# A change to a kernel

A Trainium2 kernel in raw Bass. Each change is traced through the code before it is run; then its result is given, and at the end why.

## The inputs

From the reference program:

~~~python
D_MODEL = 1024
BATCH = 1
SEQ = 256
DEPTH = 1
GRID_W = 64
CTX_LEN = 256
RMS_EPS = 1e-6
N_MOD = 6
NA_HEADS = 8
NA_HEAD_DIM = 64
NA_WIDTH = NA_HEADS * NA_HEAD_DIM
WIN_ROWS = 8
WIN_COLS = 16
NA_QCB = 16
NA_KCB = 32
HG_HEADS = 4
HG_DK = 128
HG_DV = 128
HG_KEY_WIDTH = HG_HEADS * HG_DK
HG_WIDTH = HG_HEADS * HG_DV
HG_CHUNK = 64
GQA_Q_HEADS = 8
GQA_KV_HEADS = 2
GQA_HEAD_DIM = 64
GQA_Q_WIDTH = GQA_Q_HEADS * GQA_HEAD_DIM
GQA_KV_WIDTH = GQA_KV_HEADS * GQA_HEAD_DIM
GQA_BLOCK = 128
ROPE_THETA = 10000.0
N_BRANCHES = 3
BRANCH_W = 512
N_GROUPS = 4
EXPERTS_PER_GROUP = 4
N_EXPERTS = N_GROUPS * EXPERTS_PER_GROUP
TOP_K = 2
EXPERT_HIDDEN = 512
IN_SPLITS = (NA_WIDTH, NA_WIDTH, NA_WIDTH,
             HG_KEY_WIDTH, HG_KEY_WIDTH, HG_KEY_WIDTH, HG_WIDTH, HG_WIDTH,
             GQA_Q_WIDTH, GQA_KV_WIDTH, GQA_KV_WIDTH,
             D_MODEL, D_MODEL, D_MODEL)
kernel_name = 'hybrid_na_hgrn2_gqa_hmoe_dit'
_drawn_inputs = setup_inputs
def setup_inputs(seed: int = 0) -> dict:
    key = jax.random.key(seed)
    ks = iter(jax.random.split(key, 32))
    d = D_MODEL
    def nrm(shape, s):
        return jax.random.normal(next(ks), shape, jnp.float32) * s
    return {
        'x': nrm((BATCH, SEQ, d), 1.0),
        'c': nrm((BATCH, d), 1.0),
        'ctx': nrm((BATCH, CTX_LEN, d), 1.0),
        'c_ctx': nrm((d,), 1.0),
        'w_ada': nrm((DEPTH, d, N_MOD * d), 0.5 * d ** -0.5),
        'b_ada': nrm((DEPTH, N_MOD * d), 0.02),
        'g_mix': 1.0 + nrm((DEPTH, d), 0.1),
        'g_ffn': 1.0 + nrm((DEPTH, d), 0.1),
        'w_in': nrm((DEPTH, d, IN_COLS), d ** -0.5),
        'na_rpb': nrm((DEPTH, NA_HEADS, 2 * WIN_ROWS - 1, 2 * WIN_COLS - 1), 0.1),
        'hg_lb_logits': nrm((DEPTH, 2, HG_KEY_WIDTH), 1.0),
        'hg_norm_g': 1.0 + nrm((DEPTH, HG_DV), 0.1),
        'gqa_qnorm_g': 1.0 + nrm((DEPTH, GQA_HEAD_DIM), 0.1),
        'gqa_knorm_g': 1.0 + nrm((DEPTH, GQA_HEAD_DIM), 0.1),
        'w_branch': nrm((DEPTH, N_BRANCHES, BRANCH_W, d), BRANCH_W ** -0.5),
        'w_out': nrm((DEPTH, d, d), d ** -0.5),
        'w_group_router': nrm((DEPTH, d, N_GROUPS), d ** -0.5),
        'b_group_router': nrm((DEPTH, N_GROUPS), 0.01),
        'w_expert_router': nrm((DEPTH, d, N_EXPERTS), d ** -0.5),
        'b_expert_router': nrm((DEPTH, N_EXPERTS), 0.01),
        'w_exp_gate': nrm((DEPTH, N_EXPERTS, d, EXPERT_HIDDEN), d ** -0.5),
        'w_exp_up': nrm((DEPTH, N_EXPERTS, d, EXPERT_HIDDEN), d ** -0.5),
        'w_exp_down': nrm((DEPTH, N_EXPERTS, EXPERT_HIDDEN, d), EXPERT_HIDDEN ** -0.5),
        'g_final': 1.0 + nrm((d,), 0.1),
    }
def setup_inputs(seed=0):
    import zlib
    import numpy as np
    out = dict(_drawn_inputs(seed))
    spreads = {}
    factors = {'b_ada': 3.642,
     'g_mix': 2.972,
     'na_rpb': 8.0,
     'hg_norm_g': 4.031,
     'gqa_qnorm_g': 8.0,
     'gqa_knorm_g': 8.0,
     'b_group_router': 53.874,
     'b_expert_router': 64.0,
     'g_ffn': 4.481}
    for name, (base, spread) in spreads.items():
        noise = np.random.default_rng([zlib.crc32(name.encode()), seed]).standard_normal(out[name].shape)
        drawn = base * np.exp(spread * noise) if base else spread * noise
        out[name] = jnp.asarray(drawn.astype(out[name].dtype))
    for name, factor in factors.items():
        out[name] = (out[name] * factor).astype(out[name].dtype)
    return out
~~~

## The kernel

This version passes the check below. Parts that the changes do not touch are left out, as marked.

~~~python
import numpy as np
import concourse.bass as bass
from concourse import mybir
from concourse.alu_op_type import AluOpType as ALU
from contextlib import ExitStack
F32 = mybir.dt.float32
I32 = mybir.dt.int32
I8 = mybir.dt.int8
ACT = mybir.ActivationFunctionType
AX = mybir.AxisListType
P = 128
D = 1024
KD = D // P
L = 256
NT = L // P
GRID = 64
ROWS = L // GRID
WR, WC = 8, 16
HD = 64
NH = 8
HGH = 4
NE = 16
NG = 4
EPG = NE // NG
# ... lines 25 to 27 left out
CAP = 64
PAIRS = NE // 2
MAXPASS = L // CAP
EPS = 1e-6
# ... lines 32 to 34 left out
ROUTES = NG + NE
FRONT = ["ada0", "ada2", "ff", "ada1", "ada3", "fb", "hq", "hg", "hi", "nk", "nq", "nv", "gq", "gkv"]
# ... lines 37 to 39 left out
FSLOTS = 3
SLOTS = 10
SLOT = 4096
RING = ((3, 4), (5, 6), (7, 1), (8, 9), (2, 0))
LAST = PAIRS - 1
# ... lines 45 to 47 left out
GROUPS = ["ada0", "ada2", "ada1", "ada3", "ff"] + FRONT[5:]
# ... lines 49 to 52 left out
def group_fills(name):
    if name[:3] == "ada":
        n = 1
    elif name in ("ff", "fb", "hi", "nk", "nv"):
        n = 4
    elif name[:2] in ("br",):
        n = 4
# ... lines 60 to 66 stand in the diff
def fill_no(name, i=0):
    return [f[:2] for f in FILLS].index((name, i))
# ... lines 69 to 84 left out
SHARED = [("ada", g) for g in (0, 2, 1, 3)] + [("kc", i) for i in range(4)]
# ... lines 86 to 89 left out
for _i in range(STEPS + 1):
    SHARED += [("ada", g) for g in ada_in_step(_i - 1)]
    if _i == 2 * 4:
# ... lines 93 to 111 stand in the diff
            if len(dims) == 2:
                v = v.rearrange("p (a b) -> p a b", b=dims[1])
            if len(dims) == 3:
                v = v.rearrange("p (a b c) -> p a b c", b=dims[1], c=dims[2])
            return v
        slot = [at(i * SLOT, SLOT) for i in range(9)]
        A0 = FSLOTS * SLOT
# ... lines 119 to 122 left out
        X = at(A0 + 7168, 8, L)
# ... lines 124 to 142 left out
        C0 = F0 + 8192
        rstd_row = at(C0, 512)
        QR = at(C0 + 1024, 4, L)
        row5 = at(C0 + 1024, D)
        v_hg = at(C0 + 2048, 4, 512)
# ... lines 148 to 154 stand in the diff
        h_sb = at(C0, KD, P)
# ... lines 156 to 162 stand in the diff
        row2 = at(C0 + 7168, D)
        bT = at(C0 + 8192, 4, L)
# ... lines 165 to 167 left out
        gq = at(C0 + 10240, NT, 512)
        gqT = at(C0 + 11264, 4, L)
# ... lines 170 to 176 stand in the diff
        pos = [E0]
        def keep(n, *dims):
            v = at(pos[0], *dims) if dims else at(pos[0], n)
            pos[0] += n
            assert pos[0] <= TOTAL, pos[0]
            return v
        small = keep(SMALL)
# ... lines 184 to 190 stand in the diff
        lower, span = keep(8), keep(8)
        lb_e, lb_p = keep(8), keep(8)
# ... lines 193 to 195 left out
        nmax = keep(32)
        sums = keep(32)
# ... lines 198 to 208 stand in the diff
        member, comb, posm = keep(32, NT, NE), keep(32, NT, NE), keep(32, NT, NE)
        count, over = keep(1), keep(3)
        passes_f = keep(1)
        slot_of, slot_ok = keep(32, NT, NE), keep(4)
# ... lines 213 to 218 stand in the diff
        passes = ctx.enter_context(nc.sbuf_tensor("passes", [1, 1], I32))
        def sem(name):
            return ctx.enter_context(nc.semaphore(name))
        x_in = [sem("x_in0"), sem("x_in1")]
        c_in, small_in, bias_in, masks_in, xnat_in, glast_in = [sem(n) for n in (
            "c_in", "small_in", "bias_in", "masks_in", "xnat_in", "glast_in")]
        w_in_ = [sem(f"weights_in{i}") for i in range(SLOTS)]
        w_used = sem("weights_used")
        fill_ready = sem("fill_ready")
        out_by = {"act": sem("fill_out_act"), "dve": sem("fill_out_dve")}
        shared_ready, shared_out = sem("shared_ready"), sem("shared_out")
        masks_ready = sem("masks_ready")
        sq_ready, rms_ready, rms_root, c_ready = sem("sq_ready"), sem("rms_ready"), sem("rms_root"), sem("c_ready")
        h_ready = sem("h_ready")
        ones_set = sem("ones_set")
        lb_in, lb_ready = sem("lb_in"), sem("lb_ready")
        silu_hg = sem("silu_hg")
        kc_ready = sem("kc_ready")
        xy_ready = sem("xy_ready")
        o_sq, o_root, b_ready = sem("o_sq"), sem("o_root"), sem("b_ready")
        g_sum, g_root, g_rec, gqa_ready = sem("g_sum"), sem("g_root"), sem("g_rec"), sem("gqa_ready")
        g_tab = sem("g_tab")
        scores_ready, max_ready, exp_ready = sem("scores_ready"), sem("max_ready"), sem("exp_ready")
        norm_ready, pv_ready, pv_out = sem("norm_ready"), sem("pv_ready"), sem("pv_out")
# ... lines 243 to 248 stand in the diff
        cut_ready = sem("cut_for_gather")
        weighted, turn_ready, cutT_ready = sem("weighted_slots"), sem("slots_turned"), sem("cut_for_scatter")
        last_down_in = [sem("last_down_in0"), sem("last_down_in1")]
        y_stored, y_in = sem("y_stored"), [sem(f"y_in{i}") for i in range(2 * NT)]
        gather_ready, h_out = sem("gather_ready"), sem("h_out")
        gate_ready, up_ready, silu_ready = sem("gate_ready"), sem("up_ready"), sem("silu_ready")
# ... lines 255 to 261 stand in the diff
        block = ctx.enter_context(nc.Block())
# ... lines 263 to 338 left out
            def link(ins):
                steps[0] += 1
                ins.then_inc(p_step, 1)
                pool.wait_ge(p_step, steps[0])
# ... lines 343 to 348 left out
                pool.tensor_tensor(c_, sm("cos"), gn, ALU.mult)
                last = pool.tensor_tensor(s_, sm("sin"), gs, ALU.mult)
# ... lines 351 to 382 left out
        def _(act):
# ... lines 384 to 447 left out
            for i in range(STEPS):
                for e in range(2):
# ... lines 450 to 452 left out
                    act.activation(probs[:, e, :], score[e][:, :], ACT.Exp, bias=nmax[:, 2 * i + e:2 * i + e + 1],
                                   accum_out=sums[:, 2 * i + e:2 * i + e + 1]).then_inc(exp_ready, 1)
                for n in FILLER_AT[i]:
                    fill(n)
                if i == G_STEP:
                    act.wait_ge(g_sum, 1)
                    act.activation(g_ms, g_ms, ACT.Sqrt, bias=sm("eps"), scale=1.0 / HD).then_inc(g_root, 1)
            act.wait_ge(out_by["act"], emptied(GATE_FILLS)[1])
            for b in range(3):
                act.activation(gates[:, b * KD:(b + 1) * KD, :], gates[:, b * KD:(b + 1) * KD, :],
# ... lines 463 to 475 stand in the diff
            act.activation(r_d, r_d, ACT.Exp).then_inc(gexp_out, 1)
            def pair(n):
                act.wait_ge(gate_ready, n + 1)
                act.wait_ge(he_ready, n)
                act.activation(sl, banks[2][:, :], ACT.Silu).then_inc(silu_ready, 1)
                act.wait_ge(turned, n + 1)
                act.wait_ge(down_ready, 2 * n)
                act.activation(heT, banks[6][:, :].rearrange("p (a b) -> p a b", b=P), ACT.Copy).then_inc(heT_ready, 1)
            for n in range(PAIRS):
                if n:
                    act.wait_ge(y_out, 2 * n)
                    act.dma_start(d["y_rows"][(n - 1) * P:n * P, :], y_sb).then_inc(y_stored, 16)
# ... lines 488 to 512 stand in the diff
        def _(pe):
# ... lines 514 to 517 left out
            def fill(n, ks=range(KD)):
# ... lines 519 to 561 left out
                elif name[:3] == "out":
                    for k in range(KD):
                        if name == "out0" and i == 0 and k % 2 == 0:
                            pe.wait_ge(out_by["dve"], 8 + k // 2 + 1)
# ... lines 566 to 572 stand in the diff
                if n >= 2:
                    pe.wait_ge(shared_out, n - 1)
                return shared[n % 2]
# ... lines 576 to 742 left out
            for b in range(3):
                if b == 0:
                    pe.wait_ge(pv_out, 2)
                elif b == 1:
                    pe.wait_ge(b_ready, 1)
                else:
# ... lines 749 to 790 stand in the diff
                    pe.wait_ge(h_out, 2 * n)
                for i in halves:
                    for c in range(4):
# ... lines 794 to 818 stand in the diff
            def turn_hidden(n):
# ... lines 820 to 836 left out
            def scatter(n):
                pe.wait_ge(cutT_ready, n - (LAST - 1))
# ... lines 839 to 843 left out
            gather(0, S_now[0])
# ... lines 845 to 860 stand in the diff
                    down(n, RING[(3 * n + 2) % 5])
# ... lines 862 to 866 left out
            n_pass = pe.value_load(passes[0:1, 0:1], min_val=1, max_val=MAXPASS)
# ... lines 868 to 884 left out
        def _(dve):
            steps = [0]
            def link(ins):
                steps[0] += 1
                ins.then_inc(v_step, 1)
                dve.wait_ge(v_step, steps[0])
            def shared_wait(n):
                dve.wait_ge(shared_ready, n + 1)
                return shared[n % 2]
# ... lines 894 to 1031 left out
            dve.scalar_tensor_tensor(out=bT, in0=o_sb, scalar=sm("hg_g"), in1=bT, op0=ALU.mult, op1=ALU.mult)\
# ... lines 1033 to 1088 left out
            values_out(3)
            dve.wait_ge(shared_out, shared_no("ada", 11) + 1)
# ... lines 1091 to 1096 stand in the diff
                dve.wait_ge(fill_ready, n + 1)
                if i == 0:
# ... lines 1099 to 1103 left out
                    dve.tensor_tensor(y, ps, g, ALU.mult).then_inc(dve_out, 1)
                else:
# ... lines 1106 to 1154 stand in the diff
            link(dve.tensor_reduce(r_m2, r_em, AX.X, ALU.max))
            dve.tensor_tensor(r_d, r_m2, r_m1, ALU.subtract).then_inc(gexp_in, 1)
            first_best(oh2, r_em, r_m2, sm("rank"), r_et, r_sm, NE)
            dve.tensor_tensor(member, oh1, oh2, ALU.add).then_inc(member_ready, 1)
            def choices():
                for j, oh in enumerate((oh1, oh2)):
                    link(dve.tensor_tensor(r_et, oh, slot_of, ALU.mult))
# ... lines 1162 to 1168 stand in the diff
                dve.tensor_copy(slot_rows[:, :], slot_at).then_inc(rows_ready, 1)
                link(dve.tensor_tensor(slot_w[:, 0:NT], slot_ok[:, 0:NT], r_w1, ALU.mult))
                link(dve.tensor_tensor(slot_w[:, NT:2 * NT], slot_ok[:, NT:2 * NT], r_w2, ALU.mult))
            def weights():
                dve.wait_ge(gexp_out, 2)
                link(dve.tensor_reduce(r_gs, r_eg, AX.X, ALU.add))
                link(dve.tensor_scalar(r_w1, r_d, 1.0, None, ALU.add))
                link(dve.tensor_tensor(r_w1, r_w1, r_gs, ALU.mult))
                link(dve.reciprocal(r_w1, r_w1))
                link(dve.tensor_tensor(r_w2, r_w1, r_d, ALU.mult))
            def weighted_choices():
                dve.tensor_tensor(oh1, oh1, wide(r_w1, NE), ALU.mult)
# ... lines 1181 to 1199 stand in the diff
                iota = slots_iota.unsqueeze(1).unsqueeze(1).broadcast_to([P, NT, 2, CAP])
                dve.tensor_tensor(dst.rearrange("p t (e c) -> p t e c", c=CAP), iota, experts_of(posm, j),
                                  ALU.is_equal).then_inc(cut_ready, 1)
            def weigh(src, n, j):
                dve.wait_ge(cut_ready, n + 1)
                dve.tensor_tensor(SW_now.rearrange("p t (e c) -> p t e c", c=CAP),
# ... lines 1206 to 1224 stand in the diff
                dve.wait_ge(turned, n)
                dve.tensor_tensor(he, sl, banks[3][:, :], ALU.mult).then_inc(he_ready, 1)
# ... lines 1227 to 1232 stand in the diff
                        dve.wait_ge(scat_ready, 4 * (n - LAST) + (2 * i + t + 1))
                        y = x_nat[:, t, 512 * i:512 * i + 512]
                        ins = dve.tensor_tensor(y, y, banks[(0, 1, 7, 2)[2 * i + t]][:, :], ALU.add)
                        ins.then_inc(scat_out, 1)
            def experts_out(n):
                if isinstance(n, int):
                    dve.wait_ge(y_stored, 16 * n)
                for i in range(2):
                    dve.wait_ge(down_ready, 2 * n + (i + 1))
                    cols = slice(512 * i, 512 * i + 512)
                    dve.tensor_tensor(y_sb[:, cols], banks[4 + i][:, :], row5[:, cols], ALU.mult).then_inc(y_out, 1)
            def gathered_back():
                for q in range(2 * NT):
                    dve.wait_ge(y_in[q], 16)
                    if q >= NT:
                        dve.drain()
                    t = q % NT
# ... lines 1250 to 1261 stand in the diff
            gated(0)
            for n in range(1, LAST + 1):
# ... lines 1264 to 1266 left out
                if n + 1 < PAIRS:
                    select(S_now[(n + 1) % 2], n + 1)
                else:
# ... lines 1270 to 1280 stand in the diff
                    dve.tensor_scalar(posm, posm, -float(CAP), None, ALU.add)
                    dve.drain()
                    with dve.Fori(0, PAIRS) as j:
# ... lines 1284 to 1287 left out
                        turned_out(n)
# ... lines 1289 to 1314 stand in the diff
    SMALL += int(np.prod(_dims))
def columns(v):
    return v.reshape(-1, P).T
def shape_constants():
    f = np.float32
    i = np.arange(P)
    rank = np.arange(NE, 0, -1, dtype=f)
    t = np.arange(L)
    pos = np.stack([t // GRID, t % GRID], axis=-1).astype(f)
    n_freq = HD // 4
    inv = np.power(f(10000.0), -np.arange(n_freq, dtype=f) / f(n_freq)).astype(f)
    ang = (pos[:, :, None] * inv).astype(f)
    cos = np.concatenate([np.cos(ang)] * 2, axis=-1).reshape(NT, P, HD).transpose(1, 0, 2)
# ... lines 1328 to 1339 stand in the diff
    out = np.zeros((P, 2 * (LEVELS - 1), P), np.float32)
# ... lines 1341 to 1412 left out
        "router_b": np.tile(np.concatenate([a["b_group_router"][0], a["b_expert_router"][0]]), (P, 1)),
# ... lines 1414 to 1426 left out
        "g_last": np.tile(a["g_final"], (P, 1)),
# ... lines 1428 to 1436 left out
~~~

## The check

Each version is built for the chip and then run in the instruction-level simulator with its race detector on. The run must end, and the outputs must be finite and agree with the reference within bounds. A version can fail by a data race, a semaphore race, a deadlock, NaN or inf, wrong values, a read of memory that it has not written, or a refusal by the build. The simulator fills memory that was never written with NaN and refuses most reads of bytes that still belong to an earlier tile.

## Change 1, to the kernel above

~~~diff
--- before.py
+++ after.py
@@ -60,7 +60,8 @@
     else:
         n = 2
     return [(name, i, "dve" if name[:2] in ("br", "ou") else "act") for i in range(n)]
-FILLS = [f for g in GROUPS for f in group_fills(g)]
+FILLS = [f for g in GROUPS if g[:3] != "out" for f in group_fills(g)]
+FILLS += [(f"out{i}", t, "dve") for t in range(NT) for i in range(2)]
 PBANKS = 3
 BANK_OF = [5 if f[0] == "ada1" else 6 if f[0] == "ada3" else n % PBANKS for n, f in enumerate(FILLS)]
 ROW_GROUPS = (4, 5, 10, 11)
@@ -93,19 +94,19 @@
         SHARED += [("gqT", 0), ("gqT", 1), ("gkT", 0)]
     if _i < STEPS:
         SHARED += [("pT", 2 * _i), ("pT", 2 * _i + 1)]
-SHARED += [("fT", i) for i in range(4)] + [("rT", 0)]
 def shared_no(name, i=0):
     return SHARED.index((name, i))
 def build(nc, d):
     ctx = ExitStack()
     with ctx:
-        TOTAL = 55360
+        TOTAL = 55520
         sb = ctx.enter_context(nc.sbuf_tensor("sb", [P, TOTAL], F32))
         banks = [ctx.enter_context(nc.psum_tensor(f"bank{i}", [P, 512], F32)) for i in range(8)]
         proj = banks[0:3]
         shared = banks[3:5]
         score = banks[5:7]
         pv_bank = banks[7]
+        route_bank = (banks[7], banks[6])
         def at(start, *dims):
             n = int(np.prod(dims))
             v = sb[:, start:start + n]
@@ -148,7 +149,6 @@
         x_nat = at(C0 + 2048, NT, D)
         AT = at(C0 + 4096, 6, 512)
         yT = at(C0 + 4096, KD, L)
-        fT = yT
         g_sq = at(C0 + 4096, 1536)
         g_rot = at(C0 + 5632, NT, 512)
         k_rot = at(C0 + 6656, NT, 128)
@@ -156,7 +156,6 @@
         g_last = at(C0 + 4096, D)
         he = at(C0 + 5120, EH)
         sl = at(C0 + 5632, EH)
-        logits_sb = at(C0 + 6144, L)
         heT = at(C0 + 6656, KH, P)
         y_sb = at(C0 + 7168, D)
         S0 = at(C0 + 7168, 8, P)
@@ -170,7 +169,7 @@
         cT = gqT
         gkT = at(C0 + 12288, 512)
         S_now = [at(C0 + 12288 + 256 * i, NT, P) for i in range(2)]
-        normed, xg, sq_out = at(0, NT, D), at(2048, NT, 512), at(A0, 2048)
+        normed, xg, sq_out = at(0, NT, D), at(2048, NT, 512), (at(3072, 1024), slot[8][:, 0:1024])
         y_back = at(2 * SLOT, 2 * NT, D)
         E0 = C0 + 12800
         consts = {}
@@ -184,7 +183,7 @@
         def sm(name):
             o, dims = SM[name]
             return small[:, o:o + int(np.prod(dims))] if len(dims) == 1 else at(E0 + o, *dims)
-        ident, ones, below, slots_iota = sm("ident"), sm("ones"), sm("below"), sm("iota")
+        ident, ones, slots_iota = sm("ident"), sm("ones"), sm("iota")
         cvec = keep(KD * 32, KD, 32)
         mod = keep(96, 48, 2)
         A_mix, A_ffn = keep(16, KD, 2), keep(8)
@@ -198,11 +197,11 @@
         stat = keep(8)
         zeros = at(C0 + 512, 256)
         ones_now = at(C0 + 768, P)
-        r_g, r_e = keep(8, NT, NG), keep(32, NT, NE)
         r_all = keep(2 * ROUTES, NT, ROUTES)
-        first_sum = keep(16)
         r_gm, r_gs, r_sm = keep(2), keep(2), keep(2)
         r_m1, r_m2, r_w1, r_w2, r_d = keep(2), keep(2), keep(2), keep(2), keep(2)
+        r_shift, r_const = keep(KD * ROUTES, KD, ROUTES), keep(ROUTES)
+        x1_part, x1_bias = keep(4), keep(2)
         r_t, r_sel, r_eg = keep(8, NT, NG), keep(8, NT, NG), keep(8, NT, NG)
         r_em, r_et = keep(32, NT, NE), keep(32, NT, NE)
         oh1, oh2 = keep(32, NT, NE), keep(32, NT, NE)
@@ -213,6 +212,8 @@
         slot_at, slot_w = keep(4), keep(4)
         xn = keep(NT * D, NT, D)
         SW_now, ST_now = keep(NT * P, NT, P), keep(NT * P, NT, P)
+        xT = [[at(C0 + 6144, 4, P), at(C0 + 6656, 4, P)],
+              [at(C0 + 12288, 4, P), sb[:, pos[0] - 2 * NT * P:pos[0]].rearrange("p (a b) -> p a b", b=P)]]
         fin_part, fin_bias = keep(4), keep(2)
         slot_rows = ctx.enter_context(nc.sbuf_tensor("slot_rows", [P, 2 * NT], I32))
         masks = ctx.enter_context(nc.sbuf_tensor("masks", [P, 2 * (LEVELS - 1), P], I8))
@@ -243,6 +244,10 @@
         sig_gates = sem("sig_gates")
         brow_in = sem("brow_in")
         x1_ready, x1_sum, x1_root, xn_ready = sem("x1_ready"), sem("x1_sum"), sem("x1_root"), sem("xn_ready")
+        x1_bias_ready, x1_rec = sem("x1_bias_ready"), sem("x1_rec")
+        xT_ready = sem("xT_ready")
+        xT_out = {"act": sem("xT_out_act"), "dve": sem("xT_out_dve")}
+        shift_ready, shift_sum, const_ready = sem("shift_ready"), sem("shift_sum"), sem("const_ready")
         router_ready, gexp_in, gexp_out = sem("router_ready"), sem("gexp_in"), sem("gexp_out")
         member_ready, pos_ready, passes_ready = sem("member_ready"), sem("pos_ready"), sem("passes_ready")
         choice_ready, rows_ready = sem("choice_ready"), sem("rows_ready")
@@ -255,7 +260,8 @@
         he_ready, turned, heT_ready = sem("he_ready"), sem("hidden_turned"), sem("heT_ready")
         down_ready, y_out = sem("down_ready"), sem("y_out")
         scat_ready, scat_out = sem("scat_ready"), sem("scat_out")
-        part_sum, sum_ready, fin_root, fin_rec = sem("part_sum"), sem("sum_ready"), sem("fin_root"), sem("fin_rec")
+        part_sum, fin_bias_ready, fin_root, fin_rec = [sem(n) for n in ("part_sum", "fin_bias_ready", "fin_root", "fin_rec")]
+        later_passes = sem("later_passes")
         xg_ready, stored = sem("xg_ready"), sem("stored")
         fin_by = {"act": sem("fin_ready_act"), "dve": sem("fin_ready_dve")}
         v_step, p_step, a_step = sem("vector_step"), sem("pool_step"), sem("scalar_step")
@@ -463,13 +469,27 @@
                                ACT.Sigmoid).then_inc(sig_gates, 1)
             act.activation(stat[:, 4:5], sm("eps"), ACT.Sqrt)
             for t in range(NT):
-                act.wait_ge(x1_ready, NT + t + 1)
-                act.activation(xn[:, t, :], x_nat[:, t, :], ACT.Square, accum_out=stat[:, t:t + 1]).then_inc(x1_sum, 1)
-            act.wait_ge(x1_sum, NT)
-            act.activation(stat[:, 0:NT], stat[:, 0:NT], ACT.Sqrt, bias=sm("eps"), scale=1.0 / D).then_inc(x1_root, 1)
-            act.wait_ge(router_ready, 1)
+                for i in range(2):
+                    u = 2 * t + i
+                    cols = slice(512 * i, 512 * i + 512)
+                    if u == 3:
+                        act.wait_ge(xT_ready, 3)
+                        act.activation(xT[1][0].rearrange("p a b -> p (a b)"), shared[0][:, :], ACT.Copy)\
+                           .then_inc(xT_out["act"], 1)
+                    act.wait_ge(x1_ready, u + 1)
+                    act.activation(xn[:, t, cols], x_nat[:, t, cols], ACT.Square, accum_out=x1_part[:, u:u + 1])\
+                       .then_inc(x1_sum, 1)
+                    act.wait_ge(x1_sum, u + 1)
+                    if i == 0:
+                        act.activation(x1_bias[:, t:t + 1], x1_part[:, u:u + 1], ACT.Identity, bias=sm("eps"),
+                                       scale=1.0 / D).then_inc(x1_bias_ready, 1)
+                act.wait_ge(x1_bias_ready, t + 1)
+                act.activation(stat[:, t:t + 1], x1_part[:, u:u + 1], ACT.Sqrt, bias=x1_bias[:, t:t + 1],
+                               scale=1.0 / D).then_inc(x1_root, 1)
+            act.wait_ge(x1_rec, NT)
+            act.activation(xn[:, 1, :], x_nat[:, 1, :], ACT.Copy, scale=stat[:, 1:2]).then_inc(xn_ready, 1)
+            act.wait_ge(router_ready, NT)
             act.dma_start(g_last, d["g_last"]).then_inc(glast_in, 16)
-            act.activation(logits_sb, pv_bank[:, 0:L], ACT.Copy).then_inc(a_step, 1)
             act.wait_ge(gexp_in, 1)
             act.activation(r_eg, r_eg, ACT.Exp).then_inc(gexp_out, 1)
             act.wait_ge(gexp_in, 2)
@@ -488,25 +508,36 @@
                 pair(n)
             act.wait_ge(passes_ready, 2)
             n_pass = act.value_load(passes[0:1, 0:1], min_val=1, max_val=MAXPASS)
+            def squares(t, i):
+                u = 2 * i + t
+                return act.activation(sq_out[i][:, 512 * t:512 * t + 512], x_nat[:, t, 512 * i:512 * i + 512], ACT.Square,
+                                      accum_out=fin_part[:, u:u + 1])
             act.activation(stat[:, 5:6], sm("eps"), ACT.Sqrt)
+            for t in range(NT):
+                act.wait_ge(scat_out, t + 1)
+                squares(t, 0).then_inc(part_sum, 1)
             with act.If(n_pass > 1):
                 with act.Fori(1, n_pass) as p:
                     with act.Fori(0, PAIRS) as j:
                         pair(p * PAIRS + j)
-            for i in range(2):
+                act.wait_ge(later_passes, 1)
+                act.drain()
                 for t in range(NT):
-                    act.wait_ge(sum_ready, 2 * i + t + 1)
-                    u = 2 * i + t
-                    act.activation(sq_out[:, 512 * u:512 * u + 512], x_nat[:, t, 512 * i:512 * i + 512], ACT.Square,
-                                   accum_out=fin_part[:, u:u + 1]).then_inc(part_sum, 1)
-                    if i == 1:
-                        act.wait_ge(part_sum, u + 1)
-                        act.wait_ge(fin_rec, t + 1)
-                        act.activation(stat[:, 2 + t:3 + t], fin_part[:, u:u + 1], ACT.Sqrt, bias=fin_bias[:, t:t + 1],
-                                       scale=1.0 / D).then_inc(fin_root, 1)
+                    squares(t, 0)
+                act.drain()
+            act.wait_ge(part_sum, NT)
+            act.activation(fin_bias, fin_part[:, 0:NT], ACT.Identity, bias=sm("eps"), scale=1.0 / D)\
+               .then_inc(fin_bias_ready, 1)
+            for t in range(NT):
+                act.wait_ge(scat_out, NT + t + 1)
+                squares(t, 1).then_inc(part_sum, 1)
+                act.wait_ge(part_sum, NT + t + 1)
+                act.wait_ge(fin_bias_ready, 1)
+                act.activation(stat[:, 2 + t:3 + t], fin_part[:, NT + t:NT + t + 1], ACT.Sqrt, bias=fin_bias[:, t:t + 1],
+                               scale=1.0 / D).then_inc(fin_root, 1)
             for t in range(NT):
                 act.wait_ge(xg_ready, t + 1)
-                act.wait_ge(fin_rec, NT + t + 1)
+                act.wait_ge(fin_rec, t + 1)
                 act.activation(normed[:, t, 0:512], xg[:, t, :], ACT.Copy, scale=stat[:, 2 + t:3 + t])\
                    .then_inc(fin_by["act"], 1)
         @block.tensor
@@ -566,7 +597,7 @@
                         ins = pe.matmul(ps[:, :], yT[:, k, i * P:(i + 1) * P], w[:, k * 512:(k + 1) * 512],
                                         start=(k == 0), stop=(k == KD - 1))
                 ins.then_inc(fill_ready, 1)
-                if n + 1 == len(FILLS) or FILLS[n + 1][0] != name:
+                if name not in [f[0] for f in FILLS[n + 1:]]:
                     pe.wait_ge(fill_ready, n + 1)
                     pe.sem_inc(w_used, 1)
             def take_shared(n):
@@ -749,42 +780,58 @@
                     pe.wait_ge(pv_out, 4)
                 for i in range(4):
                     fill(fill_no(f"br{b}", i))
-            for n in range(fill_no("out0"), len(FILLS)):
-                fill(n)
+            pe.wait_ge(shift_ready, 1)
+            pe.matmul(pv_bank[:, 64:64 + KD * ROUTES], ones, r_shift.rearrange("p k n -> p (k n)"),
+                      start=True, stop=True).then_inc(shift_sum, 1)
             def keep_warm(n):
                 for _ in range(n):
                     pe.matmul(score[0][:, :], ident, small[:, 0:512], start=True, stop=True)
-            keep_warm(5)
-            for q in range(4):
-                if q == 0:
-                    pe.wait_ge(xn_ready, NT)
-                elif q > 1:
-                    keep_warm(1)
-                ps = take_shared(shared_no("fT", q))
-                for c in range(2):
-                    for t in range(NT):
-                        k = 2 * q + c
-                        ins = pe.transpose(ps[:, c * L + t * P:c * L + (t + 1) * P], xn[:, t, k * P:(k + 1) * P], ident)
-                ins.then_inc(shared_ready, 1)
-            keep_warm(1)
-            pe.wait_ge(shared_out, shared_no("fT", 3) + 1)
-            pe.wait_ge(pv_out, 4)
-            for k in range(KD):
-                q = 32 * (k % 4)
-                ins = pe.matmul(pv_bank[q:q + 32, 0:L], sm("router")[:, k, :], fT[:, k, :],
-                                start=(k < 4), stop=(k >= KD - 4))
-            ins.then_inc(router_ready, 1)
-            keep_warm(2)
-            pe.wait_ge(a_step, 1)
-            ps = take_shared(shared_no("rT"))
-            for t in range(NT):
-                ins = pe.transpose(ps[:, t * P:(t + 1) * P], logits_sb[:, t * P:(t + 1) * P], ident)
-            ins.then_inc(shared_ready, 1)
+            def turn_tokens(t, h):
+                pe.wait_ge(x1_ready, 2 * t + h + 1)
+                if t == 0 and h == 0:
+                    pe.wait_ge(shared_out, len(SHARED))
+                if t:
+                    pe.wait_ge(xT_out["dve"], h + 1)
+                for c in range(4):
+                    k = 4 * h + c
+                    ins = pe.transpose(shared[h][:, c * P:(c + 1) * P], x_nat[:, t, k * P:(k + 1) * P], ident)
+                ins.then_inc(xT_ready, 1)
+            def route(t, h):
+                if t == 0 and h == 0:
+                    pe.wait_ge(const_ready, 1)
+                if t == 0:
+                    pe.wait_ge(xT_out["dve"], h + 1)
+                elif h == 0:
+                    pe.wait_ge(xT_out["act"], 1)
+                else:
+                    pe.wait_ge(xT_out["dve"], 3)
+                for c in range(4):
+                    k = 4 * h + c
+                    ins = pe.matmul(route_bank[t][:, 0:ROUTES], xT[t][h][:, c, :], sm("router")[:, k, 0:ROUTES],
+                                    start=(k == 0), stop=(k == KD - 1))
+                if h == 1:
+                    ins.then_inc(router_ready, 1)
+            first_out = fill_no("out0")
+            for n in range(first_out, first_out + 3):
+                fill(n)
+            turn_tokens(0, 0)
+            turn_tokens(0, 1)
+            fill(first_out + 3)
+            turn_tokens(1, 0)
+            route(0, 0)
+            turn_tokens(1, 1)
+            route(0, 1)
+            route(1, 0)
+            route(1, 1)
             keep_warm(4)
             pe.wait_ge(member_ready, 1)
-            both = member.rearrange("p t n -> p (t n)")
-            pe.matmul(pv_bank[:, 0:32], below, both, start=True, stop=True)
-            pe.matmul(pv_bank[:, 32:64], ones, both, start=True, stop=True).then_inc(pos_ready, 1)
+            pe.matmul(pv_bank[:, 256:288], sm("upto"), member.rearrange("p t n -> p (t n)"), start=True, stop=False)
+            pe.matmul(pv_bank[:, 272:288], ones, member[:, 0, :], start=False, stop=True).then_inc(pos_ready, 1)
+            for t in range(NT):
+                ins = pe.matmul(score[1][:, 288:304], ones, member[:, t, :], start=(t == 0), stop=(t == NT - 1))
+            ins.then_inc(pos_ready, 1)
+            keep_warm(1)
+            pe.wait_ge(xn_ready, NT)
             def gather(n, S, halves=range(2)):
                 if 0 in halves:
                     pe.wait_ge(cut_ready, n + 1)
@@ -794,25 +841,25 @@
                         for t in range(NT):
                             ins = pe.matmul(banks[i][:, c * P:(c + 1) * P], xn[:, t, (4 * i + c) * P:(4 * i + c + 1) * P],
                                             S[:, t, :], start=(t == 0), stop=(t == NT - 1))
-                    if i == 1:
-                        ins.then_inc(gather_ready, 1)
+                    ins.then_inc(gather_ready, 1)
             def take_pair(m):
                 for s in RING[m % 5]:
                     pe.wait_ge(w_in_[s], slot_value(s) + 16 * (m // 5 + 1))
             def retake(r, n):
                 for s in RING[r]:
                     pe.wait_ge(w_in_[s], slot_value(s) + 16 * (5 - LAST) + n * 16)
-            def two_experts(bank, pair_, parts, lhsT, o=0):
+            def two_experts(bank, pair_, parts, lhsT, o=0, n=None):
                 for k in range(parts):
+                    if n is not None and k % 4 == 0:
+                        pe.wait_ge(h_out, 2 * n + (k // 4 + 1))
                     for e in range(2):
                         ins = pe.matmul(bank[e * CAP:(e + 1) * CAP, :], lhsT[:, k, e * CAP:(e + 1) * CAP],
                                         slot[pair_[e]][:, o + k * 512:o + (k + 1) * 512],
                                         start=(k == 0), stop=(k == parts - 1))
                 return ins
             def gate(n, pair_):
-                pe.wait_ge(h_out, 2 * n + 2)
                 pe.wait_ge(silu_ready, n)
-                two_experts(banks[2], pair_, KD, h_sb).then_inc(gate_ready, 1)
+                two_experts(banks[2], pair_, KD, h_sb, n=n).then_inc(gate_ready, 1)
             def up(n, pair_):
                 pe.wait_ge(he_ready, n)
                 two_experts(banks[3], pair_, KD, h_sb).then_inc(up_ready, 1)
@@ -845,16 +892,14 @@
             for n in range(PAIRS):
                 take_pair(3 * n)
                 gate(n, RING[3 * n % 5])
-                if n == 0:
-                    gather(1, S_now[1])
                 take_pair(3 * n + 1)
                 up(n, RING[(3 * n + 1) % 5])
-                if 0 < n < LAST:
+                if n < LAST:
                     gather(n + 1, S_now[(n + 1) % 2], (0,))
                 if n == LAST:
                     turn_weighted(n)
                 turn_hidden(n)
-                if 0 < n < LAST:
+                if n < LAST:
                     gather(n + 1, S_now[(n + 1) % 2], (1,))
                 if n < LAST:
                     take_pair(3 * n + 2)
@@ -1091,6 +1136,11 @@
             link(dve.tensor_tensor(mod[:, 24:40, 0], mod[:, 24:40, 0], b_ada[:, 24:40], ALU.add))
             link(dve.tensor_scalar(A_ffn, mod[:, 32:40, 0], 1.0, None, ALU.add))
             link(dve.tensor_tensor(A_ffn, A_ffn, sm("g_ffn"), ALU.mult))
+            routes = sm("router")[:, :, 0:ROUTES]
+            dve.tensor_tensor(r_shift, routes, mod[:, 24:32, 0].unsqueeze(2).broadcast_to([P, KD, ROUTES]), ALU.mult)\
+               .then_inc(shift_ready, 1)
+            dve.wait_ge(shift_ready, 1)
+            link(dve.tensor_tensor(routes, routes, A_ffn.unsqueeze(2).broadcast_to([P, KD, ROUTES]), ALU.mult))
             dve_out = out_by["dve"]
             for n in range(fill_no("br0"), fill_no("out0")):
                 b, i = int(FILLS[n][0][2]), FILLS[n][1]
@@ -1106,49 +1156,59 @@
                     link(dve.tensor_tensor(g, ps, g, ALU.mult))
                     dve.wait_ge(dve_out, 4 * (b - 1) + i + 1)
                     dve.tensor_tensor(y, y, g, ALU.add).then_inc(dve_out, 1)
+            dve.wait_ge(shift_sum, 1)
+            link(dve.tensor_reduce(r_const, pv_bank[:, 64:64 + KD * ROUTES].rearrange("p (k n) -> p n k", k=KD), AX.X, ALU.add))
+            dve.tensor_tensor(r_const, r_const, sm("router_b"), ALU.add).then_inc(const_ready, 1)
             dve.wait_ge(xnat_in, 16)
-            for n in range(fill_no("out0"), len(FILLS)):
+            def residual(n):
                 i, t = int(FILLS[n][0][3]), FILLS[n][1]
                 cols = slice(512 * i, 512 * i + 512)
                 dve.wait_ge(fill_ready, n + 1)
                 dve.tensor_tensor(xn[:, t, cols], banks[BANK_OF[n]][:, :], row2[:, cols], ALU.mult).then_inc(dve_out, 1)
                 dve.wait_ge(dve_out, emptied(n)[1])
                 dve.tensor_tensor(x_nat[:, t, cols], x_nat[:, t, cols], xn[:, t, cols], ALU.add).then_inc(x1_ready, 1)
-            dve.wait_ge(x1_root, 1)
-            link(dve.reciprocal(stat[:, 0:NT], stat[:, 0:NT]))
-            for t in range(NT):
-                dve.tensor_scalar(xn[:, t, :], x_nat[:, t, :], stat[:, t:t + 1], None, ALU.mult).then_inc(xn_ready, 1)
-            for q in range(4):
-                n = shared_no("fT", q)
-                ps = shared_wait(n)
-                for c in range(2):
-                    k = 2 * q + c
-                    ins = dve.tensor_scalar(fT[:, k, :], ps[:, c * L:(c + 1) * L], A_ffn[:, k:k + 1],
-                                            mod[:, 3 * KD + k, 0:1], ALU.mult, ALU.add)
-                ins.then_inc(shared_out, 1)
+            def tokens_out(t, h):
+                dve.wait_ge(xT_ready, 2 * t + h + 1)
+                dve.tensor_copy(xT[t][h].rearrange("p a b -> p (a b)"), shared[h][:, :]).then_inc(xT_out["dve"], 1)
+            def rstd(t):
+                dve.wait_ge(x1_root, t + 1)
+                dve.reciprocal(stat[:, t:t + 1], stat[:, t:t + 1]).then_inc(x1_rec, 1)
+                dve.wait_ge(x1_rec, t + 1)
+            def logits(t):
+                dve.wait_ge(router_ready, t + 1)
+                return dve.scalar_tensor_tensor(out=r_all[:, t, :], in0=route_bank[t][:, 0:ROUTES],
+                                                scalar=stat[:, t:t + 1], in1=r_const, op0=ALU.mult, op1=ALU.add)
+            first_out = fill_no("out0")
+            residual(first_out)
+            residual(first_out + 1)
+            rstd(0)
+            dve.tensor_scalar(xn[:, 0, :], x_nat[:, 0, :], stat[:, 0:1], None, ALU.mult).then_inc(xn_ready, 1)
+            residual(first_out + 2)
+            tokens_out(0, 0)
+            tokens_out(0, 1)
+            residual(first_out + 3)
+            tokens_out(1, 1)
+            rstd(1)
+            dve.wait_ge(const_ready, 1)
+            logits(0)
+            link(logits(1))
             def wide(v, n):
                 return v.unsqueeze(2).broadcast_to([P, NT, n])
             def first_best(dst, x, best, weight, tmp, tmp_max, n):
-                link(dve.tensor_tensor(tmp, x, wide(best, n), ALU.is_equal))
-                link(dve.tensor_tensor(tmp, tmp, weight.unsqueeze(1).broadcast_to([P, NT, n]), ALU.mult))
+                for t in range(NT):
+                    ins = dve.scalar_tensor_tensor(out=tmp[:, t, :], in0=x[:, t, :], scalar=best[:, t:t + 1], in1=weight,
+                                                   op0=ALU.is_equal, op1=ALU.mult)
+                link(ins)
                 link(dve.tensor_reduce(tmp_max, tmp, AX.X, ALU.max))
                 link(dve.tensor_tensor(dst, tmp, wide(tmp_max, n), ALU.is_equal))
-            ps = shared_wait(shared_no("rT"))
-            parts = ps[:, 0:L].rearrange("p (t q n) -> p t n q", t=NT, q=4)[:, :, 0:ROUTES, :]
-            dve.tensor_reduce(r_all, parts, AX.X, ALU.add).then_inc(shared_out, 1)
-            dve.wait_ge(shared_out, shared_no("rT") + 1)
-            link(dve.tensor_tensor(r_all, r_all, sm("router_b").unsqueeze(1).broadcast_to([P, NT, ROUTES]), ALU.add))
-            dve.tensor_copy(r_g, r_all[:, :, 0:NG])
-            link(dve.tensor_copy(r_e, r_all[:, :, NG:ROUTES]))
+            r_g, r_e = r_all[:, :, 0:NG], r_all[:, :, NG:ROUTES]
             link(dve.tensor_reduce(r_gm, r_g, AX.X, ALU.max))
             dve.tensor_tensor(r_eg, r_g, wide(r_gm, NG), ALU.subtract).then_inc(gexp_in, 1)
             first_best(r_sel, r_g, r_gm, sm("rank")[:, NE - NG:NE], r_t, r_sm, NG)
-            sel = r_sel.rearrange("p t g -> p (t g)").unsqueeze(2).broadcast_to([P, NT * NG, EPG])
-            em = r_em.rearrange("p t (g e) -> p (t g) e", g=NG)
-            link(dve.tensor_tensor(em, r_e.rearrange("p t (g e) -> p (t g) e", g=NG), sel, ALU.mult))
             link(dve.tensor_scalar(r_t, r_sel, -1.0, -NEG, ALU.add, ALU.mult))
-            outside = r_t.rearrange("p t g -> p (t g)").unsqueeze(2).broadcast_to([P, NT * NG, EPG])
-            link(dve.tensor_tensor(em, em, outside, ALU.add))
+            outside = r_t.unsqueeze(3).broadcast_to([P, NT, NG, EPG])
+            link(dve.tensor_tensor(r_em.rearrange("p t (g e) -> p t g e", g=NG), r_e.rearrange("p t (g e) -> p t g e", g=NG),
+                                   outside, ALU.add))
             link(dve.tensor_reduce(r_m1, r_em, AX.X, ALU.max))
             first_best(oh1, r_em, r_m1, sm("rank"), r_et, r_sm, NE)
             link(dve.scalar_tensor_tensor(out=r_em, in0=oh1, scalar=3 * NEG, in1=r_em, op0=ALU.mult, op1=ALU.add))
@@ -1162,7 +1222,7 @@
                     link(dve.tensor_reduce(slot_at[:, NT * j:NT * j + NT], r_et, AX.X, ALU.add))
                     link(dve.tensor_tensor(r_et, oh, posm, ALU.mult))
                     link(dve.tensor_reduce(slot_ok[:, NT * j:NT * j + NT], r_et, AX.X, ALU.add))
-                link(dve.tensor_scalar(slot_ok, slot_ok, float(CAP), None, ALU.is_lt))
+                link(dve.tensor_scalar(slot_ok, slot_ok, float(CAP + 1), None, ALU.is_lt))
                 link(dve.tensor_scalar(slot_w, slot_at, float(STORED), None, ALU.is_lt))
                 link(dve.tensor_tensor(slot_ok, slot_ok, slot_w, ALU.mult))
                 link(dve.tensor_tensor(slot_at, slot_at, slot_ok, ALU.mult))
@@ -1181,19 +1241,14 @@
                 link(dve.tensor_tensor(oh2, oh2, wide(r_w2, NE), ALU.mult))
                 dve.tensor_tensor(comb, oh1, oh2, ALU.add).then_inc(choice_ready, 1)
             def count_passes():
-                link(dve.tensor_tensor(first_sum, first_sum, pv_bank[:, 48:64], ALU.add))
-                link(dve.tensor_reduce(count, first_sum, AX.X, ALU.max))
+                dve.wait_ge(pos_ready, 2)
+                link(dve.tensor_reduce(count, score[1][:, 288:304], AX.X, ALU.max))
                 link(dve.tensor_scalar(over, sm("limits"), count, None, ALU.is_lt))
                 link(dve.tensor_reduce(passes_f, over, AX.X, ALU.add))
                 dve.tensor_scalar(passes[0:1, 0:1], passes_f[0:1, :], 1.0, None, ALU.add).then_inc(passes_ready, 2)
-            weights()
             dve.wait_ge(pos_ready, 1)
-            link(dve.tensor_copy(posm, pv_bank[:, 0:32].rearrange("p (t n) -> p t n", t=NT)))
-            link(dve.tensor_copy(first_sum, pv_bank[:, 32:48]))
-            link(dve.tensor_tensor(posm[:, 1, :], posm[:, 1, :], first_sum, ALU.add))
             dve.wait_ge(member_ready, 1)
-            link(dve.scalar_tensor_tensor(out=posm, in0=posm, scalar=1.0, in1=member, op0=ALU.add, op1=ALU.mult))
-            link(dve.tensor_scalar(posm, posm, -1.0, None, ALU.add))
+            link(dve.tensor_tensor(posm, pv_bank[:, 256:288].rearrange("p (t n) -> p t n", t=NT), member, ALU.mult))
             def experts_of(v, j):
                 return v[:, :, bass.ds(2 * j, 2)].unsqueeze(3).broadcast_to([P, NT, 2, CAP])
             def select(dst, j):
@@ -1206,19 +1261,15 @@
                                   src.rearrange("p t (e c) -> p t e c", c=CAP), experts_of(comb, j), ALU.mult)\
                    .then_inc(weighted, 1)
             select(S_now[0], 0)
-            def spread(v):
-                return v.unsqueeze(2).broadcast_to([P, 4, P])
             def modulate(n):
-                dve.wait_ge(gather_ready, n + 1)
                 dve.wait_ge(up_ready, n)
                 for i in range(2):
-                    ps = banks[i][:, :].rearrange("p (a b) -> p a b", b=P)
-                    dve.tensor_tensor(h_sb[:, 4 * i:4 * i + 4, :], ps, spread(A_ffn[:, 4 * i:4 * i + 4]), ALU.mult)
-                dve.drain()
-                for i in range(2):
-                    hh = h_sb[:, 4 * i:4 * i + 4, :]
-                    dve.tensor_tensor(hh, hh, spread(mod[:, 3 * KD + 4 * i:3 * KD + 4 * i + 4, 0]), ALU.add)\
-                       .then_inc(h_out, 1)
+                    dve.wait_ge(gather_ready, 2 * n + (i + 1))
+                    for c in range(4):
+                        k = 4 * i + c
+                        ins = dve.tensor_scalar(h_sb[:, k, :], banks[i][:, c * P:(c + 1) * P], A_ffn[:, k:k + 1],
+                                                mod[:, 3 * KD + k, 0:1], ALU.mult, ALU.add)
+                    ins.then_inc(h_out, 1)
             def gated(n):
                 dve.wait_ge(silu_ready, n + 1)
                 dve.wait_ge(up_ready, n + 1)
@@ -1227,6 +1278,9 @@
             def turned_out(n):
                 dve.wait_ge(turn_ready, n - (LAST - 1))
                 dve.tensor_copy(ST_now, banks[7][:, 0:NT * P].rearrange("p (t c) -> p t c", t=NT)).then_inc(cutT_ready, 1)
+            def scaled_tokens():
+                for t in range(NT):
+                    ins = dve.tensor_tensor(xg[:, t, :], x_nat[:, t, 0:512], g_last[:, 0:512], ALU.mult)
             def scattered(n):
                 for i in range(2):
                     for t in range(NT):
@@ -1250,12 +1304,11 @@
                     dve.scalar_tensor_tensor(out=x_nat[:, t, :], in0=y_back[:, q, :], scalar=slot_w[:, q:q + 1],
                                              in1=x_nat[:, t, :], op0=ALU.mult, op1=ALU.add)
                 dve.drain()
+            select(S_now[1], 1)
+            weights()
             modulate(0)
-            select(S_now[1], 1)
             count_passes()
-            for e in range(NE):
-                ins = dve.tensor_scalar(slot_of[:, :, e], posm[:, :, e], float(CAP * e), None, ALU.add)
-            link(ins)
+            link(dve.tensor_tensor(slot_of, posm, sm("first_slot").unsqueeze(1).broadcast_to([P, NT, NE]), ALU.add))
             choices()
             weighted_choices()
             dve.wait_ge(choice_ready, 1)
@@ -1270,11 +1323,14 @@
                     weigh(S_now[n % 2], n, n)
                 experts_out(n - 1)
             n_pass = dve.value_load(passes[0:1, 0:1], min_val=1, max_val=MAXPASS)
+            gated(LAST)
+            turned_out(LAST)
             gathered_back()
-            turned_out(LAST)
-            gated(LAST)
             experts_out(LAST)
             scattered(LAST)
+            dve.wait_ge(glast_in, 16)
+            dve.wait_ge(scat_out, NT)
+            scaled_tokens()
             with dve.If(n_pass > 1):
                 with dve.Fori(1, n_pass) as p:
                     dve.drain()
@@ -1289,26 +1345,23 @@
                         gated(n)
                         experts_out(n)
                         scattered(n)
+                dve.drain()
+                dve.sem_inc(later_passes, 1)
+                scaled_tokens()
+                dve.drain()
             dve.drain()
-            dve.sem_inc(sum_ready, 2 * NT)
-            dve.wait_ge(glast_in, 16)
-            for t in range(NT):
-                dve.tensor_tensor(xg[:, t, :], x_nat[:, t, 0:512], g_last[:, 0:512], ALU.mult).then_inc(xg_ready, 1)
-            for t in range(NT):
-                dve.wait_ge(part_sum, t + 1)
-                dve.tensor_scalar(fin_bias[:, t:t + 1], fin_part[:, t:t + 1], 1.0 / D, EPS, ALU.mult, ALU.add)\
-                   .then_inc(fin_rec, 1)
+            dve.sem_inc(xg_ready, NT)
             for t in range(NT):
                 dve.wait_ge(fin_root, t + 1)
                 dve.reciprocal(stat[:, 2 + t:3 + t], stat[:, 2 + t:3 + t]).then_inc(fin_rec, 1)
             for t in range(NT):
-                dve.wait_ge(fin_rec, NT + t + 1)
+                dve.wait_ge(fin_rec, t + 1)
                 dve.scalar_tensor_tensor(out=normed[:, t, 512:1024], in0=x_nat[:, t, 512:1024], scalar=stat[:, 2 + t:3 + t],
                                          in1=g_last[:, 512:1024], op0=ALU.mult, op1=ALU.mult).then_inc(fin_by["dve"], 1)
 SM = {}
 SMALL = 0
-for _name, *_dims in (("ident", P), ("ones", P), ("below", P), ("stream0", P), ("iota", CAP), ("eps", 1), ("limits", MAXPASS - 1),
-                      ("rank", NE), ("b_ada", 48), ("g_mix", KD), ("g_ffn", KD), ("lb", 8), ("hg_g", 1),
+for _name, *_dims in (("ident", P), ("ones", P), ("upto", P), ("stream0", P), ("iota", CAP), ("eps", 1), ("limits", MAXPASS - 1),
+                      ("rank", NE), ("first_slot", NE), ("b_ada", 48), ("g_mix", KD), ("g_ffn", KD), ("lb", 8), ("hg_g", 1),
                       ("gqn", HD), ("gqn_swapped", HD), ("gkn", HD), ("gkn_swapped", HD),
                       ("router_b", ROUTES), ("router", KD, 32), ("cos", NT, HD), ("sin", NT, HD)):
     SM[_name] = (SMALL, _dims)
@@ -1328,12 +1381,12 @@
     sin = np.concatenate([-np.sin(ang), np.sin(ang)], axis=-1).reshape(NT, P, HD).transpose(1, 0, 2)
     return {
         "ident": np.eye(P, dtype=f), "ones": np.ones((P, P), f),
-        "below": (i[:, None] < i[None, :]).astype(f),
+        "upto": (i[:, None] <= i[None, :]).astype(f),
         "stream0": np.tile((i[:, None] % 32 == 0).astype(f), (1, P)),
-        "iota": np.tile(np.arange(CAP, dtype=f), (P, 1)),
+        "iota": np.tile(np.arange(1, CAP + 1, dtype=f), (P, 1)),
         "eps": np.full((P, 1), EPS, f),
         "limits": np.tile(np.arange(1, MAXPASS, dtype=f) * CAP, (P, 1)),
-        "rank": np.tile(rank, (P, 1)), "cos": cos.astype(f), "sin": sin.astype(f),
+        "rank": np.tile(rank, (P, 1)), "first_slot": np.tile(np.arange(NE, dtype=f) * CAP - 1, (P, 1)), "cos": cos.astype(f), "sin": sin.astype(f),
     }
 def level_masks():
     i = np.arange(P)
~~~

### Trace

1. The hunks in order.
 - FILLS: out fills become out0/t0, out1/t0, out0/t1, out1/t1.
 - SHARED loses fT and rT.
 - TOTAL goes to 55520. `route_bank` is banks 7 and 6. fT and logits_sb go. sq_out moves to 3072 and slot 8.
 - `below` becomes `upto`. r_shift, r_const, x1_part, x1_bias and the four xT buffers appear.
 - New semaphores appear; sum_ready goes.
 - ACT: half-row squares, one xT copy, xn[1], split final squares, `later_passes`.
 - PE: w_used rule, shift matmul, turn_tokens, route, member sums, gather_ready per half, h_out waits inside gate.
 - DVE: folded router, new residual order, routing, 1-based positions, one-step modulate, new tail.
 - Host: `upto`, iota 1..64, first_slot.

2. Fills. Is a weight slot released early? `if name not in [f[0] for f in FILLS[n + 1:]]` fires for out0 at its third position and for out1 at the fourth, each after `pe.wait_ge(fill_ready, n + 1)`. The order stays out0, out1. DVE runs `residual` in FILLS order, so the dve_out counts match. The hidden part of `fill` holds the bank wait; the fourth out fill shares a bank (n % 3) with the first, which DVE empties first. Closed.

3. Space. Small +16; r_g, r_e and first_sum −56; r_shift 160, r_const 20, x1_part 4, x1_bias 2. Net +146 words against +160 in TOTAL, so the `keep` assertion holds. 55520 × 4 = 222080 bytes, plus 16 for slot_rows, 4 for passes and the masks (LEVELS hidden; 1792 if it is 8): about 223892 of 229376. The old 221440 already exceeded 208 KiB, so the scratch deduction does not bind here.

4. xT placement. xT[0] is C0+6144..7168, formerly AT, g_rot, k_rot. AT's readers are PE steps before `pe.wait_ge(shared_out, len(SHARED))`; g_rot and k_rot are read by GpSimd before `gqa_ready`, which PE waits for earlier still. row2 starts at C0+7168 and yT ends at C0+6144: no overlap with buffers still in use. xT[1][0] is C0+12288..12800, over gkT and S_now; `select(S_now[0], 0)` follows router_ready 2, so route has read it. xT[1][1] is `pos[0] - 512`, exactly SW_now plus ST_now, which are first written near LAST. Closed.

5. Shift and fold. DVE writes r_shift, waits shift_ready, then scales the router in place with a link. The PE sum lands in bank 7 columns 64..223, after `pv_out` 4. DVE reduces it over k, adds router_b, raises const_ready; `route(0, 0)` waits for that before touching bank 7. Algebra: rstd·x·(A·W) + shift·W + b, the modulated logits.

6. Turn and route by hand. PE does three fills, then turns (0,0) and (0,1) at x1_ready 1 and 2, then the fourth fill. Turn (1,0) needs x1_ready 3 and xT_out dve 1; turn (1,1) needs x1_ready 4 and dve 2. DVE does residuals 0 and 1, rstd(0), residual 2, tokens (0,0) and (0,1), residual 3, tokens (1,1). ACT at u = 3 waits xT_ready 3 before x1_ready 4. Can this cycle? Turn (1,0) needs only residual 2 and token copy (0,0), neither of which needs ACT's u = 3. rstd(0) needs x1_ready 2 only. No cycle. Bank 3 is next written by up(0), behind xT_out act.

7. Norm. x1_part[u] is waited by x1_sum u+1, the bias by x1_bias_ready t+1, then sqrt(part1/D + part0/D + eps). ACT's scrap square overwrites xn[t, cols] only after x1_ready, when DVE's add has read it. DVE writes xn[0] after x1_root 1; ACT writes xn[1] after x1_rec 2. Two engines raise xn_ready, but PE waits for the full 2, so no partial count matters.

8. Routing. `r_all` is linked before r_g and r_e are read; `first_best` runs two ops and links the last on an in-order engine. Adding NEG without masking leaves chosen experts unchanged, while outside ones sit near NEG, above the 3·NEG penalty for the first pick; the second best is still inside the group of four. The 4-D views have three free dimensions. NEG is on a left-out line; its use as a large negative is unchanged.

9. Positions. The first matmul gives `upto` over columns 256..287 with start. The second adds token block 0 totals to 272..287 without start; the Trainium skill's PSUM page says set bits accumulate, and the first matmul set them. Inclusive ranks start at 1, nonmembers are 0. iota 1..64, `CAP + 1` with is_lt, and first_slot 64e−1 agree. A later pass subtracts 64 and keeps the base. Counts in bank 6 columns 288..303 sum both blocks.

10. Bank conflict between those? DVE reads bank 7 after pos_ready 1 while PE writes bank 6; count_passes waits 2. Bank 6 is rewritten by the hidden-turn transpose, which needs `he` from gated(0), placed after count_passes on DVE. keep_warm writes only bank 5. Closed.

11. Expert loop. gather(0) raises gather_ready to 2; modulate(0) waits 1 and 2. Gate waits h_out 1 at k = 0 and 2 at k = 4. gather(1) halves run after up(0) and after the turn; h_out 2 precedes them. For n = 3: gather_ready 7 and 8, h_out 7 and 8, and up_ready 3 protects h_sb. At n = 7: 15 and 16, no further gather. select(1) precedes modulate(0), so cut_ready 2 is met.

12. Tail. gated(7), turned_out, then gathered_back: PE turns the weights after up(7) and before the hidden turn, so no wait is circular. xg and sq_out[0] lie in slot 0, ring 4, last used by up(6) (m = 19). sq_out[1] is in slot 8, which down(7) (m = 23) reads; scat_out 3 follows that. Could later-pass loads hit slot 0? `retake` offsets by `5 - LAST`, the value for a load after m = 20..22, which excludes rings 3 and 4; the loop itself is left out.

13. Later passes. ACT's first squares precede its own Silu in the pass, and DVE's x_nat write needs that Silu; the Trainium skill's ScalarE queue is strict FIFO. Afterwards DVE drains and raises later_passes, ACT recomputes and drains. fin_part 0..1 feed the bias after part_sum 2; 2 and 3 feed the roots; fin_rec is now 1 and 2 everywhere. xg_ready follows a drain.

14. Weighing. No printed line leaves an unordered access, a short count or an illegal operand. The riskiest new access is ACT's scrap write to slot 8, closed by `act.wait_ge(scat_out, NT + t + 1)`; next is xT over S_now, closed by `router_ready`. The forecast is a pass, with remaining doubt in the hidden loaders and pass loop.

Verdict before the run: it passes the check (chance of passing: 79 in 100).

### Result

The version passed the check. It also gave the right result on a Trainium2 chip.

## Why change 1 passed

A near version failed with a data race:

~~~text
RaceCondition: Single-core race (core 0)
READ(sb) without proper synchronization with prior op WRITE(sb) which is DVE instruction #490, but this READ is only synchronized with DVE instructions through #488.
Prior Instruction I-4266 : DVE TensorTensor wait:S[scat_ready]>=1 out=[dt.float32@sb_set+38912:[[55520, 128], [1, 512]]] in=[dt.float32@sb_set+38912:[[55520, 128], [1, 512]], dt.float32@bank0_set:[[512, 128], [1, 512]]] op=AluOpType.add  update:S[scat_out]++1
[cut]
~~~

From that version to this one (the hunks that bear on the fault; 5 others are left out):

~~~diff
--- before.py
+++ after.py
@@ -1281,6 +1282,6 @@
                 for t in range(NT):
                     ins = dve.tensor_tensor(xg[:, t, :], x_nat[:, t, 0:512], g_last[:, 0:512], ALU.mult)
-            def scattered(n, halves=range(2)):
-                for i in halves:
+            def scattered(n):
+                for i in range(2):
                     for t in range(NT):
                         dve.wait_ge(scat_ready, 4 * (n - LAST) + (2 * i + t + 1))
@@ -1327,8 +1328,8 @@
             gathered_back()
             experts_out(LAST)
-            scattered(LAST, (0,))
+            scattered(LAST)
             dve.wait_ge(glast_in, 16)
+            dve.wait_ge(scat_out, NT)
             scaled_tokens()
-            scattered(LAST, (1,))
             with dve.If(n_pass > 1):
                 with dve.Fori(1, n_pass) as p:
~~~

The place most easily broken is the early `scaled_tokens()`, which reads `x_nat[:, t, 0:512]` on DVE just after `scattered(LAST)` adds into the same words. `dve.wait_ge(scat_out, NT)` keeps it right: scat_out reaches 2 after the adds for i = 0, t = 0 and 1, exactly the columns read.

The near version ran `scattered(LAST, (0,))`, waited only on glast_in, then read. Its message names the write: the add waiting `S[scat_ready]>=1` from bank0, the i = 0, t = 0 add, DVE #490. A read was ordered only through #488. The reader is not named; it is likely the first multiply of `scaled_tokens`, since ACT's `squares(t, 0)` waits `scat_out` t + 1.

The deciding rule, that DVE program order does not make a same-engine read-after-write safe, is stated by the Trainium skill's VectorE page, and the message enforces it. That page also measured one intervening DVE op as enough. In the near version such an op stood between each add and its read, so the checker is stricter there; its effect on a chip was not run. In the kernel before the change, `dve.drain()` separated the adds from the multiplies.

The trace in hindsight. Steps 12 and 13 come nearest to the deciding place, but neither asks whether `scaled_tokens` may read what `scattered(LAST)` just wrote, and `dve.wait_ge(scat_out, NT)` is never quoted. Step 14 names the slot 8 scrap write as riskiest, closed by `act.wait_ge(scat_out, NT + t + 1)`; that line does close it, but the near run broke elsewhere. Steps 4 (readers of the old buffers), 8 (NEG), 11 (the DVE loop's `modulate` calls) and 12 (`the loop itself is left out`) rest partly on lines not printed. The pass settles those doubts for the paths this input takes; whether it takes a later pass is not shown.

To carry over. When a change moves a VectorE read closer to VectorE writes of the same SBUF words and away from a drain, look for a wait on the writes' own semaphore, with a count that covers the words read.
